# A change to a kernel

A Trainium2 kernel in Tile. Each change is traced through the code before it is run; then its result is given, and at the end why.

## The inputs

From the reference program:

~~~python
D_MODEL = 1024
BATCH = 1
SEQ = 1024
DEPTH = 1
DEC_BATCH = 1
DEC_SEQ = 64
PAST_LEN = 1024
CHUNK = 64
EPS = 1e-6
NEG_INF = -1e30
RET_HEADS = 4
RET_DK = 256
RET_DV = D_MODEL // RET_HEADS
ROPE_BASE = 10000.0
SWA_HEADS = 16
SWA_KV_HEADS = 2
SWA_GROUP = SWA_HEADS // SWA_KV_HEADS
SWA_HD = 64
WINDOW = 128
WIN_CHUNKS = WINDOW // CHUNK
REL_BUCKETS = 32
REL_MAX_DIST = 128
N_MEM = 256
MEM_HEADS = 4
MEM_HD = D_MODEL // MEM_HEADS
D_FF = -(-(8 * D_MODEL) // (3 * 256)) * 256
SPLIT_SIZES = (RET_HEADS * RET_DK, RET_HEADS * RET_DK, RET_HEADS * RET_DV, RET_HEADS * RET_DV,
               SWA_HEADS * SWA_HD, SWA_KV_HEADS * SWA_HD, SWA_KV_HEADS * SWA_HD, D_MODEL, D_MODEL)
SPLIT_OFFS = tuple(int(o) for o in np.cumsum(SPLIT_SIZES)[:-1])
D_IN = sum(SPLIT_SIZES)
kernel_name = 'hybrid_retention_swa_stream_step'
~~~

The reference program's inputs, by name, type and shape:

~~~text
x_prompt: float32 [1, 1024, 1024]
x_sample: float32 [1, 64, 1024]
cache_ret_state: float32 [1, 1, 4, 256, 256]
cache_swa_k: float32 [1, 1, 128, 2, 64]
cache_swa_v: float32 [1, 1, 128, 2, 64]
cache_mem_k: float32 [1, 1, 256, 4, 256]
cache_mem_v: float32 [1, 1, 256, 4, 256]
mem_prompt: float32 [1, 256, 1024]
rel_bias: float32 [32, 16]
g_attn: float32 [1, 1024]
w_in: float32 [1, 1024, 7424]
w_ret_out: float32 [1, 1024, 1024]
w_swa_out: float32 [1, 1024, 1024]
w_mix_out: float32 [1, 1024, 1024]
swa_sinks: float32 [1, 16]
g_cross: float32 [1, 1024]
g_mem: float32 [1, 1024]
w_cq: float32 [1, 1024, 1024]
w_mk: float32 [1, 1024, 1024]
w_mv: float32 [1, 1024, 1024]
w_co: float32 [1, 1024, 1024]
g_ffn: float32 [1, 1024]
w_gate: float32 [1, 1024, 2816]
w_up: float32 [1, 1024, 2816]
w_down: float32 [1, 2816, 1024]
g_final: float32 [1024]
~~~

## The kernel

This version passes the check below. Parts that the changes do not touch are left out, as marked.

~~~python
# ... lines 1 to 5 stand in the diff
import concourse.tile as tile
from concourse import mybir
from concourse.bass_utils import run_bass_kernel_spmd
F32 = mybir.dt.float32
F32R = mybir.dt.float32r
AF = mybir.ActivationFunctionType
ALU = mybir.AluOpType
AX = mybir.AxisListType
PSUM = bass.MemoryType.PSUM
DRAM = bass.MemoryType.DRAM
P = 128
D = 1024
KT = D // P
SEQ = 1024
SMP = 64
T = SEQ + SMP
CH = ((0, 384), (384, 384), (768, 320))
CQ = ((0, 256), (256, 256), (512, 256), (768, 320))
BLK = 256
NBLK = SEQ // BLK
H = 4
NMEM = 256
DFF = 2816
FT = DFF // P
GROUPS = (8, 8, 6)
EPS = 1e-6
NPAIR = 8
NKEY = 192
KC = SEQ + P + SMP
HALF = T // 2
HC = HALF // 2
OPS = ("B11", "T1", "T2", "B21", "T3", "B22", "T4", "B12")
def shape_constants():
    f32 = np.float32
    half = 128
    inv = f32(10000.0) ** (-np.arange(half, dtype=f32) / f32(half))
# ... lines 42 to 46 left out
    same = (i // 64) == (j // 64)
# ... lines 48 to 80 left out
    ctx = ExitStack()
    with tile.TileContext(nc, schedule_with_timeline_sim=True) as tc, ctx:
        Kernel(nc, tc, io, decay).run()
class Ring:
    def __init__(self, pool):
        self.pool, self.next = pool, 0
    def tile(self, name, dt=F32R, slot=None):
        if slot is None:
            slot, self.next = self.next, (self.next + 1) % KT
        return self.pool.tile([P, 2, T], dt, tag=f"slot{slot}", name=name)
class Kernel:
# ... lines 92 to 99 left out
    def split(self, src, hi, lo):
        self.last_cast = self.nc.scalar.copy(hi, src).ins
# ... lines 102 to 105 left out
        raw = room() if room else self.wp.tile([P, 1024], F32, tag="raw", bufs=2, name="raw")
        self.loaded = self.load(raw[:, :blocks * width].rearrange("p (a b) -> p a b", b=width), src)
        return raw
    def unit_parts(self, raw, blocks, width=P):
# ... lines 110 to 117 left out
        return self.wp.tile([P, 2, 512], F32R, tag="wq", bufs=self.wbufs, name="wq")
    def mm3(self, ps, wh, wl, xh, xl, start, stop):
        mm = self.nc.tensor.matmul
        mm(ps, wh, xh, start=start, stop=False)
        mm(ps, wh, xl, start=False, stop=False)
        self.last_mm = mm(ps, wl, xh, start=False, stop=stop).ins
    def dense(self, unit, xs, c0, n):
        ps = self.dense_psum()
        nk = len(xs)
        for k in range(nk):
            self.mm3(ps[:, :n], *unit[k], xs[k][:, 0, c0:c0 + n], xs[k][:, 1, c0:c0 + n], k == 0, k == nk - 1)
        self.run_later()
        return ps[:, :n]
    def run_later(self):
        later, self.later = self.later, []
        for f in later:
            f()
    def weight_ops(self, raws, n=512, skip=()):
        nc = self.nc
        half = [[raws[i][:, j * n:(j + 1) * n] for j in range(2)] for i in range(2)]
        (a11, a12), (a21, a22) = half
        add, sub = ALU.add, ALU.subtract
        w = {}
        def put(name, src):
            if name in skip:
                return
            q = w[name] = self.new_op()
            self.split(src, q[:, 0, :n], q[:, 1, :n])
        tt = nc.gpsimd.tensor_tensor
        put("P1", a11)
        put("P2", a12)
        tt(out=a11, in0=a11, in1=a21, op=sub)
# ... lines 150 to 165 stand in the diff
            for c in range(2):
                cs = slice(c * HC, (c + 1) * HC)
                mm(ps[:, c, :HC], w[:, 0, ks], x[:, 0, cs], start=start, stop=False)
                mm(ps[:, c, :HC], w[:, 0, ks], x[:, 1, cs], start=False, stop=False)
# ... lines 170 to 177 stand in the diff
    def plain_weights(self, raws, n=512):
        w = {}
        for j in range(2):
            for i in range(2):
                q = w[i, j] = self.new_op()
                self.split(raws[i][:, j * n:(j + 1) * n], q[:, 0, :n], q[:, 1, :n])
        return w
    def plain(self, w, x, emit, early=None):
        ps = {}
        def part(i, t, j):
            if j == 0:
                ps[i, t] = self.bank_pair()
            return self.multiply(ps[i, t], w[i, j], x[f"B{j + 1}{t + 1}"], j == 0, j == 1)
        for i, t in ((0, 0), (1, 0), (0, 1)):
            part(i, t, 0)
        if early is not None:
            with self.tc.issue_after(self.last_mm):
                early()
        out = [part(i, 0, 1) for i in range(2)]
        out.append(part(0, 1, 1))
        with self.tc.issue_after(self.last_mm):
            self.run_later()
        for (i, t), o in zip(((0, 0), (1, 0), (0, 1)), out):
            emit(i, t, o, None)
        part(1, 1, 0)
        emit(1, 1, part(1, 1, 1), None)
# ... lines 204 to 221 stand in the diff
        nc.scalar.mul(hi, src, g[:, k:k + 1])
        nc.vector.scalar_tensor_tensor(lo, src, g[:, k:k + 1], hi.bitcast(F32), ALU.mult, ALU.subtract)
    def add_square(self, acc, src, first, pool, n):
        nc = self.nc
        if first:
            nc.scalar.activation(acc, src, AF.Square)
        else:
            sq = pool.tile([P, 384], F32, tag="sq", bufs=1, name="sq")
            nc.scalar.activation(sq[:, :n], src, AF.Square)
            nc.vector.tensor_tensor(out=acc, in0=acc, in1=sq[:, :n], op=ALU.add)
    def rsqrt(self, out, ps, count, root=None, times=None):
        with self.tc.high_priority():
            self.rsqrt_steps(out, ps, count, root, times)
    def rsqrt_steps(self, out, ps, count, root, times):
        nc = self.nc
        np_, n = out.shape
        v = self.np.tile([P, 16], F32, tag="v", bufs=2, name="rs_v")[:np_, :n]
        t = self.np.tile([P, 16], F32, tag="t", bufs=2, name="rs_t")[:np_, :n]
        nc.vector.tensor_scalar(v, ps, 1.0 / count, EPS, ALU.mult, ALU.add)
        nc.scalar.activation(out, v, AF.Sqrt)
        nc.vector.reciprocal(out, out)
        nc.vector.tensor_tensor(out=t, in0=out, in1=out, op=ALU.mult)
        nc.vector.scalar_tensor_tensor(t, t, -0.5, v, ALU.mult, ALU.mult)
        nc.vector.scalar_tensor_tensor(out, t, 1.5, out, ALU.add, ALU.mult)
        if root is not None:
            nc.vector.tensor_tensor(out=root, in0=v, in1=out, op=ALU.mult)
        if times is not None:
            nc.vector.tensor_tensor(out=out, in0=out, in1=times, op=ALU.mult)
    def token_rstd(self, r, squares, spans, count, root=None, times=None):
        ps = self.norm_psum("pt")
        pv = ps[:, :2 * len(spans)].rearrange("p (t two) -> p t two", two=2)
# ... lines 253 to 265 left out
    def spread(self, out, r):
# ... lines 267 to 269 left out
        pb = self.norm_psum("pb")
        for i, (a, w) in enumerate(spans):
            nc.tensor.matmul(pb[:, a:a + w], r[:, i:i + 1].broadcast_to([P, P]), self.ident, start=True, stop=True)
        nc.scalar.copy(out, pb[:, :n])
    def run(self):
        nc, tc, io = self.nc, self.tc, self.io
        with ExitStack() as ctx:
            cp = ctx.enter_context(tc.tile_pool(name="const", bufs=1, reuse_waits="tile"))
            self.np = ctx.enter_context(tc.tile_pool(name="norm", bufs=1, reuse_waits="tile"))
            dp = ctx.enter_context(tc.tile_pool(name="scratch", bufs=1, reuse_waits="tile", space=DRAM))
# ... lines 280 to 284 left out
            self.rstd = cp.tile([P, T], F32, name="rstd")
# ... lines 286 to 304 left out
            with ExitStack() as sctx:
                self.rings = [Ring(sctx.enter_context(tc.tile_pool(name=f"ring{i}", bufs=1, reuse_waits="tile", side="right")))
                              for i in range(2)]
                self.mem = sctx.enter_context(ExitStack())
                with self.weights(5):
                    self.project_phase()
                with self.weights(6):
# ... lines 312 to 315 left out
                    rp = sctx.enter_context(tc.tile_pool(name="rf", bufs=1, reuse_waits="tile", side="right"))
                    self.rstd_f = rp.tile([P, T], F32, name="rstd_f")
                    self.temp = sctx.enter_context(ExitStack())
# ... lines 319 to 322 left out
    def weights(self, bufs):
        self.wbufs = bufs
        with ExitStack() as ctx:
            self.wp = ctx.enter_context(self.tc.tile_pool(name="weights", bufs=2, reuse_waits="tile"))
            yield
    @contextmanager
    def plain_psum(self, **where):
        with ExitStack() as ctx:
            pd = ctx.enter_context(self.tc.tile_pool(name="pd", bufs=3, reuse_waits="tile", space=PSUM, **where))
            self.dense_psum = lambda: pd.tile([P, 512], F32, tag="d", name="pd")
            yield
    def new_b12(self, ctx, **where):
        bp = ctx.enter_context(self.tc.tile_pool(name="b12", bufs=1, reuse_waits="tile", **where))
        self.b12 = bp.tile([P, 4, 2, HALF], F32R, name="b12")
    def start_phase(self, ctx):
# ... lines 338 to 341 left out
        self.ops, self.slots = {}, {}
        self.new_b12(ctx)
        sp = ctx.enter_context(tc.tile_pool(name="sp", bufs=1, reuse_waits="tile"))
        self.early = [sp.tile([P, 2, HC], F32, name=f"early{i}") for i in range(4)]
        xr = lambda: sp.tile([P, HALF], F32, tag="xr", bufs=4, name="xr")
        raws = [self.wp.tile([P, 1024], F32, tag="raw", bufs=2, name="raw") for i in range(2)]
# ... lines 348 to 366 left out
    def token_squares(self):
        nc, tags = self.nc, ("kt", "vb", "ss", "st")
        for t in range(2):
            hs = slice(t * HALF, (t + 1) * HALF)
            for k in range(KT):
                x = self.ra.tile([P, HALF], F32, tag=tags[k % 4], bufs=1, name="xsq")
                self.load(x, self.io["xT"][k, :, hs])
                acc = self.rstd[:, hs]
                nc.scalar.activation(x if k else acc, x, AF.Square)
                if k:
                    nc.vector.tensor_tensor(out=acc, in0=acc, in1=x, op=ALU.add)
    def token_roots(self):
        nc = self.nc
        ps = self.norm_psum("pt")
        pv = ps[:, :18].rearrange("p (t two) -> p t two", two=2)
        for i in range(9):
            w = P if i < 8 else SMP
            nc.tensor.matmul(pv[:w, i, :], self.rstd[:, i * P:i * P + w], self.ones[:, :2], start=True, stop=True)
        self.rsqrt(self.rtok[:, :8], pv[:, :8, 0], D)
        self.rsqrt(self.rtok[:SMP, 8:], pv[:SMP, 8:, 0], D)
    def spread_roots(self):
        for c0, n in ((0, 512), (512, 512), (1024, SMP)):
            pb = self.norm_psum("pb")
# ... lines 390 to 393 left out
            self.nc.scalar.copy(self.rstd[:, c0:c0 + n], pb[:, :n])
    def memory_phase(self, mp):
        nc, tc, io = self.nc, self.tc, self.io
        g_mem = self.gains[:, 4, :]
        mr = self.mem.enter_context(tc.tile_pool(name="mr", bufs=1, reuse_waits="tile", side="right"))
# ... lines 399 to 402 left out
        for k in range(KT):
# ... lines 404 to 406 left out
            if k:
                nc.scalar.activation(x, x, AF.Square)
                nc.vector.tensor_tensor(out=macc, in0=macc, in1=x, op=ALU.add)
# ... lines 410 to 423 left out
        for h in range(2):
            us = [self.unit(io["w_mv"][h, i], 4, 256, room) for i in range(2)]
            for t in range(2):
                ps = self.dense_psum()
                for k in range(KT):
                    x = ms[k][:, :, t * P:(t + 1) * P]
                    self.mm3(ps[:, :256], x[:, 0], x[:, 1], *us[k // 4][k % 4], k == 0, k == KT - 1)
                o = out()
                nc.scalar.mul(o, ps[:, :256], self.mtok[:, t:t + 1])
                self.store(self.d_mv[h, :, t, :], o)
                self.store(io["o_mv"][t * P:(t + 1) * P, h * 256:(h + 1) * 256], o)
            yield
    def bias_table(self):
        nc, io = self.nc, self.io
        t = self.ra.tile([P, BLK + 16], F32, tag="sf", bufs=1, name="table")
        rb = self.ra.tile([P, 2, BLK], F32, tag="o", bufs=1, name="rb")[:16, 0, :]
        table, onehot = t[:32, BLK:], t[:32, :BLK]
        self.load(table, io["rel_bias"])
        self.load(onehot, io["c_onehot"])
        pb = self.norm_psum("pb")
        nc.tensor.matmul(pb[:16, :256], table, onehot, start=True, stop=True)
        nc.vector.tensor_copy(rb, pb[:16, :256])
        self.store(self.d_rb.rearrange("h (i c) -> h i c", c=256), rb.unsqueeze(1).broadcast_to([16, 64, 256]))
        row = self.np.tile([1, 16], F32, tag="row", bufs=1, name="row")
        self.load(row, io["sinks"])
        ps = self.norm_psum("ps")
        nc.tensor.matmul(ps[:, :16], self.ones[:1, :], row, start=True, stop=True)
        for e in range(2):
            rows = slice(e * 64, (e + 1) * 64)
            nc.vector.tensor_copy(self.sinks[rows, :], ps[rows, :16].rearrange("p (a b) -> p a b", b=2)[:, :, e])
    def project_phase(self):
# ... lines 455 to 461 stand in the diff
            first = self.start_phase(sctx)
            stage = self.early
            count = [0]
            half = lambda t: slice(t * HALF, (t + 1) * HALF)
            flat = lambda o: o.rearrange("p b c -> p (b c)")
            def staged():
                count[0] += 1
                return stage[(count[0] - 1) % len(stage)]
            def taken(ps, sb):
                o = staged()
                if sb is None:
                    nc.scalar.copy(o, ps)
                else:
                    nc.vector.tensor_tensor(out=o, in0=ps, in1=sb, op=ALU.add)
# ... lines 476 to 484 stand in the diff
                        r = op.tile([P, HALF], F32, tag="other", bufs=4, name="other")
                        self.load(r, other(i)[:, half(t)])
                        nc.gpsimd.tensor_tensor(out=o, in0=o, in1=r, op=ALU.mult)
                    put(i, t, o)
                cast = self.last_cast
                self.strassen(w, self.ops, emit)
                return cast
            def rotated(w, h, j):
                done = {}
                def emit(i, t, ps, sb):
                    done[i, t] = taken(ps, sb)
                    if (1 - i, t) not in done:
                        return
                    a, b = done[0, t], done[1, t]
                    cos, sin = (rope[:, i, half(t)] for i in range(2))
                    sa, sb = flat(staged()), flat(staged())
                    tt = nc.vector.tensor_tensor
                    tt(out=sa, in0=a, in1=sin, op=ALU.mult)
                    tt(out=sb, in0=b, in1=sin, op=ALU.mult)
                    tt(out=a, in0=a, in1=cos, op=ALU.mult)
                    tt(out=b, in0=b, in1=cos, op=ALU.mult)
                    nc.gpsimd.tensor_tensor(out=a, in0=a, in1=sb, op=ALU.subtract)
                    nc.gpsimd.tensor_tensor(out=b, in0=b, in1=sa, op=ALU.add)
                    self.store(self.d_qkv[j, 2 * h, :, half(t)], a)
                    self.store(self.d_qkv[j, 2 * h + 1, :, half(t)], b)
                self.strassen(w, self.ops, emit)
            def values(w, h, by=self.strassen):
                def emit(i, t, ps, sb):
                    self.store(self.d_qkv[2, 2 * h + i, :, half(t)], taken(ps, sb))
                by(w, self.ops, emit)
            pair = lambda w, h: self.load_ops([io[w][2 * h + i] for i in range(2)])
            def queries(p):
                def put(i, t, o):
                    d = self.d_sq[p, :, :, i, :]
                    r = lambda x: x.rearrange("p (c q) -> p c q", q=64)
                    if t == 0:
                        self.store(d[:, 0:8, :], r(o[:, :512]))
                        self.store(d[:, 8, 0:32], o[:, 512:])
                    else:
                        self.store(d[:, 8, 32:64], o[:, :32])
                        self.store(d[:, 9:17, :], r(o[:, 32:]))
                return put
            values(first, 0, self.plain)
            first = pair("w_k", 0)
            sctx.close()
            stage, count = self.stage_tiles(), [0]
            with ExitStack() as rctx:
                self.ra = rctx.enter_context(tc.tile_pool(name="ra", bufs=1, reuse_waits="tile"))
                rope = self.ra.tile([P, 2, T], F32, name="rope")
                for t in range(2):
                    self.load(rope[:, :, half(t)], io["c_rope"][:, :, half(t)])
                for h in range(H):
                    rotated(pair("w_k", h) if h else first, h, 1)
# ... lines 538 to 552 left out
            op = ctx.enter_context(tc.tile_pool(name="op", bufs=1, reuse_waits="tile"))
            mp = ctx.enter_context(tc.tile_pool(name="mp", bufs=1, reuse_waits="tile"))
            self.dense_psum = lambda: self.norm_psum("pd")
            memory = self.memory_phase(mp)
            project(self.load_ops((io["w_sk"], io["w_sv"])), lambda i, t, o: self.store(self.d_skv[i, :, half(t)], o))
            project(pair("w_sq", 3), queries(3))
            steps = [0, 0, 0, 0, 1, 2, 2, 2, 3, 3, 2, 0]
            for idx, w, act in ((1, "w_ga", AF.Sigmoid), (0, "w_rg", AF.Silu), (2, "w_gb", AF.Sigmoid)):
                for m in range(0, KT, 2):
                    store = nc.scalar.dma_start if idx else self.store
                    put = lambda i, t, o, idx=idx, m=m, store=store: store(self.d_gate[idx][m + i, :, half(t)], o)
                    other = None if idx else lambda i, m=m: self.d_ret[m + i]
                    with tc.issue_after(project(pair(w, m // 2), put, act, other)):
# ... lines 566 to 592 left out
    def retention(self, h):
        nc, io = self.nc, self.io
        mm = nc.tensor.matmul
# ... lines 596 to 603 left out
        for b in range(NBLK):
# ... lines 605 to 634 left out
            for jt, first, a, n in ((0, 0, 0, BLK), (1, P, BLK, BLK - P)):
                nc.vector.scalar_tensor_tensor(sf[:, a:a + n], pss[:, jt, first:], self.rtok[:, 2 * b + jt:2 * b + jt + 1],
# ... lines 637 to 644 left out
            if b == 0:
                state = new("state")
                nc.scalar.copy(state, pkv)
            else:
                nc.vector.scalar_tensor_tensor(state, state, g256, pkv, ALU.mult, ALU.add)
            po = self.bank("po")
            for it in range(2):
                for jt in range(it + 1):
                    at = slice((it + jt) * P, (it + jt + 1) * P)
                    self.mm3(po[:, it, :], ss[:, 0, at], ss[:, 1, at], vb[:, 0, jt, :], vb[:, 1, jt, :],
# ... lines 655 to 677 left out
        for dt in range(2):
            mm(pss[:SMP, 0, :SMP], kf[:, dt, :], qf[:, dt, :], start=dt == 0, stop=dt == 1)
# ... lines 680 to 683 left out
        for dt in range(2):
            mm(po[:SMP, 0, :], qf[:, dt, :], s0[:, dt, :], start=dt == 0, stop=False)
        mm(po[:SMP, 0, :], sf[:SMP], kv[:SMP, 1, :], start=False, stop=True)
        pkv = self.bank("pkvs")
        for dt in range(2):
            mm(pkv[:, dt, :], kv[:SMP, 0, dt * P:(dt + 1) * P], kv[:SMP, 1, :], start=True, stop=True)
        nc.vector.scalar_tensor_tensor(s0, s0, g64, pkv, ALU.mult, ALU.add)
        self.store(io["o_rss"][h].rearrange("(t p) e -> p t e", p=P), s0)
        self.ret_out(h, po, 8, SEQ, SMP)
    def ret_out(self, h, po, t0, c0, n):
# ... lines 694 to 700 left out
        nc.scalar.copy(o[:w, :nt], po[:w, :nt])
# ... lines 702 to 716 left out
            raw = self.wp.tile([P, 1024], F32, tag="raw", bufs=2, name="raw")
# ... lines 718 to 740 left out
    def in_order(self, emit):
        with self.tc.issue_after(self.last_mm):
            return emit()
    def pieces(self, unit, xs, c0, n):
        ps = self.dense_psum()
        nk = len(xs)
        for k in range(nk):
            x = xs[k][:, :, c0:c0 + n]
# ... lines 749 to 752 left out
    def swa(self, ctx, fill):
        nc, tc, io = self.nc, self.tc, self.io
        if True:
            sw = self.sw = ctx.enter_context(tc.tile_pool(name="sw", bufs=5, reuse_waits="tile"))
            pw = ctx.enter_context(tc.tile_pool(name="pw", bufs=1, reuse_waits="tile", space=PSUM))
            mm = nc.tensor.matmul
            flat = [t.rearrange("p a b -> p (a b)") for t in self.ring_tiles(0, KT, "swin", F32)]
            kT, vT = flat[0][:, :KC], flat[5][:, :KC]
            bias = flat[2][:, :NPAIR * NKEY].rearrange("p (a b) -> p a b", b=NKEY)
            sinks = self.sinks
            qTs = [t[:, :16 * 2 * 64].rearrange("p (i c e) -> p i c e", i=4, c=4) for t in (flat[1], flat[7])]
            vts = [flat[4][:, i * P:(i + 1) * P] for i in range(17)] + [flat[0][:, KC + i * P:KC + (i + 1) * P] for i in range(3)]
            self.lds = [t[:, i * 384:(i + 1) * 384] for t in (flat[3], flat[6]) for i in range(5)]
# ... lines 766 to 784 left out
            def values(lo):
                if lo not in vtok:
# ... lines 787 to 790 left out
                    nc.scalar.copy(vt[:n, :], pt[:n, :P])
# ... lines 792 to 800 left out
            def scores(c, hf):
# ... lines 802 to 806 left out
                for i in range(2):
                    for v in range(2):
                        self.last_mm = mm(pss[:, v, i * NKEY:i * NKEY + nk], qT[rows[v], 2 * hf + i, c % 4, :],
# ... lines 810 to 816 left out
                if nk == NKEY:
                    fl = lambda x: x.rearrange("p v i n -> p v (i n)")
                    nc.vector.scalar_tensor_tensor(fl(t), pss[:, :, :2 * NKEY], 0.125, fl(bs[:, :, hf]), ALU.mult, ALU.add)
                else:
                    for v in range(2):
                        nc.vector.scalar_tensor_tensor(t[:, v, :, :nk], ps[:, v, :, :nk], 0.125, bs[:, v, hf, :, j0:],
                                                       ALU.mult, ALU.add)
# ... lines 824 to 828 left out
                nc.vector.tensor_tensor(out=es, in0=snk, in1=nm, op=ALU.add)
# ... lines 830 to 833 left out
                nc.vector.tensor_tensor(out=den, in0=den, in1=es, op=ALU.add)
# ... lines 835 to 839 left out
            def turn(c, hf):
# ... lines 841 to 845 left out
                for k0 in range(0, nk, P):
# ... lines 847 to 851 left out
                    if len(parts) == 0:
                        nc.scalar.copy(pT[:n, :], pp[:n, :])
# ... lines 854 to 857 left out
            def weigh(c, hf):
# ... lines 859 to 862 left out
                for j, (val, pT, n) in enumerate(parts):
                    for v in range(2):
                        self.last_mm = mm(po[rows[v], hf * 256:(hf + 1) * 256], val[:n, rows[v]], pT[:n, v * 256:(v + 1) * 256],
# ... lines 866 to 911 left out
    def filler(self):
        nc, tc, io = self.nc, self.tc, self.io
        if True:
# ... lines 915 to 944 left out
            for m in range(KT):
                u = self.unit(io["w_ret_out"][m], KT)
                for c0, n in CH:
                    g = ld()
                    self.load(g[:, :n], self.d_gate[1][m, :, c0:c0 + n])
                    for ps in self.pieces(u, rets, c0, n):
                        if ps is None:
# ... lines 952 to 955 left out
    def merge_swa(self):
        nc, tc, io = self.nc, self.tc, self.io
        with ExitStack() as ctx:
            bp = ctx.enter_context(tc.tile_pool(name="bq", bufs=2, reuse_waits="tile"))
            pn = ctx.enter_context(tc.tile_pool(name="pnb", bufs=1, reuse_waits="tile", space=PSUM))
            self.norm_psum = lambda name: pn.tile([P, 512], F32, tag="n", name=name)
# ... lines 962 to 970 left out
            for m, u, (c0, n) in self.m_major(unit("w_swa_out"), CH, lead=2):
# ... lines 972 to 976 left out
                nc.vector.tensor_tensor(out=a[:, :n], in0=a[:, :n], in1=g[:, :n], op=ALU.add)
                self.split(a[:, :n], mixs[m][:, 0, c0:c0 + n], mixs[m][:, 1, c0:c0 + n])
            self.xs = self.ring_tiles(0, KT, "xc")
            for m, u, (c0, n) in self.m_major(unit("w_mix_out"), CH):
# ... lines 981 to 984 left out
                nc.vector.tensor_tensor(out=x, in0=ps, in1=x, op=ALU.add)
                self.store(self.d_h[0][m, :, c0:c0 + n], x)
                acc = self.rstd[:, c0:c0 + n]
                self.gained(self.xs[m], c0, n, x, self.gains[:, 1, :], m)
                self.add_square(acc, x, m == 0, bp, n)
                if m == KT - 1:
                    root = self.root[:, c0 // 384, :]
                    self.later.append(lambda acc=acc, root=root: self.to_rstd(acc, acc, root=root))
    def cross_phase(self):
        nc, tc, io = self.nc, self.tc, self.io
        mm = nc.tensor.matmul
        with ExitStack() as ctx:
            cp = ctx.enter_context(tc.tile_pool(name="cp", bufs=1, reuse_waits="tile"))
            pc = ctx.enter_context(tc.tile_pool(name="pc", bufs=1, reuse_waits="tile", space=PSUM))
            self.norm_psum = lambda name: pc.tile([P, 512], F32, tag="t", name=name)
# ... lines 1000 to 1012 left out
            def attend(h):
# ... lines 1014 to 1023 left out
                for c0, n in CQ:
                    ps = [self.dense(us[i], self.xs, c0, n) for i in range(2)]
                    qf = t2("qf")
                    for i in range(2):
                        nc.vector.tensor_tensor(out=qf[:, i, :], in0=ps[i][:, :256], in1=self.rstd[:, c0:c0 + 256], op=ALU.mult)
                    qs = cp.tile([P, 2, 2, 256], F32R, tag="qs", bufs=2, name="cqs")
                    self.split(qf, qs[:, 0], qs[:, 1])
                    if n > 256:
                        qsm = cp.tile([P, 2, SMP], F32, tag="qsm", bufs=1, name="qsm")
                        for i in range(2):
                            nc.vector.tensor_tensor(out=qsm[:, i, :], in0=ps[i][:, 256:n], in1=self.rstd[:, SEQ:T], op=ALU.mult)
# ... lines 1035 to 1060 left out
                for dt in range(2):
                    mm(pss[:SMP, 0, :], qsm[:, dt, :], ck[:, dt, :], start=dt == 0, stop=dt == 1)
# ... lines 1063 to 1070 left out
                for dt in range(2):
                    for kt in range(2):
                        mm(po[:, dt, :SMP], cv[:, kt, dt * P:(dt + 1) * P], pT[:, kt, :], start=kt == 0, stop=kt == 1)
# ... lines 1074 to 1079 left out
    def cross_out_phase(self):
        nc, tc, io = self.nc, self.tc, self.io
        with ExitStack() as ctx:
            cq = ctx.enter_context(tc.tile_pool(name="cq", bufs=1, reuse_waits="tile"))
            ctx.enter_context(self.plain_psum(side="right"))
            pn = ctx.enter_context(tc.tile_pool(name="pnc", bufs=1, reuse_waits="tile", space=PSUM, side="right"))
            self.norm_psum = lambda name: pn.tile([P, 512], F32, tag="n", name=name)
# ... lines 1087 to 1091 left out
            for m, u, (c0, n) in self.m_major(units, CH, tail=2):
# ... lines 1093 to 1098 left out
                nc.vector.tensor_tensor(out=x, in0=ps, in1=x, op=ALU.add)
                self.store(self.d_h[1][m, :, c0:c0 + n], x)
                acc = self.rstd_f[:, c0:c0 + n]
                nc.vector.scalar_tensor_tensor(self.xg[m][:, c0:c0 + n], x, self.gains[:, 2, m:m + 1],
                                               self.rstd[:, c0:c0 + n], ALU.mult, ALU.mult)
                self.add_square(acc, x, m == 0, cq, n)
                if m == KT - 1:
                    root = self.root[:, c0 // 384, :]
                    def first(acc=acc, root=root):
                        rs.append(self.some_rstd(acc, times=root))
                    norms.append((first, lambda acc=acc, i=len(norms): self.spread(acc, rs[i])))
# ... lines 1110 to 1121 left out
        ring, slots = self.slots[name]
# ... lines 1123 to 1131 left out
        self.nc.vector.tensor_tensor(out=out, in0=a, in1=b, op=ALU.subtract)
        self.put_op(name, k, out)
    def operands_early(self):
        self.op_tiles(0, ("B11", "T1"))
        b12 = self.ops["B12"] = [self.b12[:, k] for k in range(4)]
        qs = [self.quarters(k) for k in range(4)]
        for k in range(4):
            self.put_op("B11", k, qs[k][0])
        for k in range(4):
            self.put_op("B12", k, qs[k][1])
    def first_sums(self):
        for k in range(4):
            b11, b12, _, _ = self.quarters(k)
            self.put_sum("T1", k, b12, b12, b11)
    def operands_late(self, sums=None):
        self.op_tiles(1, ("B21", "B22", "T2", "T3"))
        qs = [self.quarters(k) for k in range(4)]
        for k, (b11, b12, b21, b22) in enumerate(qs):
            self.put_op("B21", k, b21)
        for k, (b11, b12, b21, b22) in enumerate(qs):
            self.put_op("B22", k, b22)
        if sums is not None:
            sums()
        for k, (b11, b12, b21, b22) in enumerate(qs):
            self.put_sum("T2", k, b12, b22, b12)
        for k, (b11, b12, b21, b22) in enumerate(qs):
            self.put_sum("T3", k, b11, b12, b11)
        self.op_tiles(0, ("T4",))
        for k, (b11, b12, b21, b22) in enumerate(qs):
            self.put_sum("T4", k, b21, b21, b12)
    def ffn_phase(self):
# ... lines 1163 to 1170 stand in the diff
                self.hp = gctx.enter_context(tc.tile_pool(name="fg", bufs=4, reuse_waits="tile"))
                self.gate_up([(f0 + j, f0 + g // 2 + j) for f0, g in zip(starts, GROUPS) for j in range(g // 2)])
            self.yp = ctx.enter_context(tc.tile_pool(name="fd", bufs=1, reuse_waits="tile"))
            self.down(starts)
    def gate_up(self, pairs):
        nc, io = self.nc, self.io
        pair = lambda w, fs: self.load_ops([io[w][f] for f in fs])
        first = self.plain_weights(self.load_raws([io["w_gate"][f] for f in pairs[0]]))
        self.operands_late()
        stage = self.stage_tiles()
        r = [self.rstd_f[:, t * HALF:(t + 1) * HALF].rearrange("p (b c) -> p b c", b=2) for t in range(2)]
        later_gates = {(i, t): stage[2 * i + t] for i in range(2) for t in range(2)}
        gates = {it: self.hl.tile([P, HALF], F32, tag="hl", name="g0").rearrange("p (b c) -> p b c", b=2) for it in later_gates}
        flat = lambda h: h.rearrange("p b c -> p (b c)")
        self.ahead = {}
        for n, fs in enumerate(pairs):
            h = {}
            if n == len(pairs) - 1:
                for name in ("B11", "B21"):
                    self.ahead[name, 0] = list(self.fetch(name, 0))
            def save(name, src, n=n):
                self.store(self.d_op[OPS.index(name), n], src)
            def gate(i, t, ps, sb):
                g = gates[i, t]
                if sb is not None:
                    nc.vector.tensor_tensor(out=g, in0=ps, in1=sb, op=ALU.add)
                nc.vector.tensor_tensor(out=g, in0=ps if sb is None else g, in1=r[t], op=ALU.mult)
                nc.scalar.activation(g, g, AF.Silu)
# ... lines 1199 to 1206 stand in the diff
                if (i, t) == (0, 1):
                    save("B12", o)
                else:
                    save({(0, 0): "B11", (1, 1): "B22", (1, 0): "B21"}[i, t], o)
                if (i, t) == (0, 1):
                    t1, t2, t3 = new(), new(), new()
                    tt(out=t1, in0=o, in1=h[0, 0], op=ALU.subtract)
                    save("T1", t1)
                    tt(out=t2, in0=h[1, 1], in1=t1, op=ALU.subtract)
                    save("T2", t2)
                    tt(out=t3, in0=h[1, 1], in1=o, op=ALU.subtract)
                    save("T3", t3)
                    h["T2"] = t2
                if (i, t) == (1, 0):
                    t4 = new()
                    tt(out=t4, in0=o, in1=h["T2"], op=ALU.subtract)
                    save("T4", t4)
            if n:
                gates = later_gates
                self.strassen(pair("w_gate", fs), self.ops, gate)
            else:
                self.plain(first, self.ops, gate, self.last_roots)
            if n == 1:
                self.temp.close()
                more = self.temp.enter_context(self.tc.tile_pool(name="hl2", bufs=6, reuse_waits="tile", side="right"))
                self.pools = (self.hl, self.hl, more, more, more) * 2
            w = pair("w_up", fs)
            if n == len(pairs) - 1:
                self.refill = lambda name: self.turn(name, 0)
            self.strassen(w, self.ops, up)
        self.refill = None
    def turn(self, name, group):
        if name == "T4":
            self.slots["B12"] = self.slots["T4"]
# ... lines 1241 to 1243 left out
    def turn_last(self, name):
        if name not in ("B21", "T4"):
# ... lines 1246 to 1258 left out
    def down(self, starts):
# ... lines 1260 to 1264 left out
        half = lambda m, t: y[m][:, t * HALF:(t + 1) * HALF]
        def add(m, i, t, ps, sb):
            v = half(m + i, t).rearrange("p (b c) -> p b c", b=2)
            if ps is not None:
                nc.vector.tensor_tensor(out=v, in0=ps, in1=v, op=ALU.add)
            if sb is not None:
                nc.gpsimd.tensor_tensor(out=v, in0=sb, in1=v, op=ALU.add)
        begun = set()
        def complete(m, c0, n):
            acc, o = self.rstd[:, c0:c0 + n], y[m][:, c0:c0 + n]
            if c0 not in begun:
                begun.add(c0)
                nc.scalar.activation(acc, o, AF.Square)
            else:
                sq = self.hl.tile([P, HALF], F32, tag="hl", name="sq")[:, :n]
                nc.scalar.activation(sq, o, AF.Square)
                nc.vector.tensor_tensor(out=acc, in0=acc, in1=sq, op=ALU.add)
# ... lines 1282 to 1284 left out
        for gi, g in enumerate(GROUPS):
            last = gi == len(GROUPS) - 1
            f0, n = starts[gi], g * P // 2
            for m in range(0, KT, 2):
                def emit(i, t, ps, sb, m=m):
                    add(m, i, t, ps, sb)
                    if last and t == 1:
                        complete(m + i, HALF, HALF)
                raws = [self.wp.tile([P, 1024], F32, tag="raw", bufs=2, name="raw") for i in range(2)]
                for i in range(2):
                    load_half(raws[i][:, :2 * n], m + i, f0, f0 + g)
                if m == KT - 4 and not last:
                    for name in ("B11", "B21" if gi == 0 else "T2"):
                        self.ahead[name, gi + 1] = list(self.fetch(name, gi + 1))
                if gi == 0:
                    for i in range(2):
                        self.load(y[m + i], self.d_h[1][m + i])
                if m == 0 and not last:
                    self.plain(self.plain_weights(raws, n), self.ops, emit)
                    for name in ("T2", "T1", "T3", "T4"):
                        self.load_operand(name, gi)
                else:
                    w = self.weight_ops(raws, n, ("P2", "P4") if last else ())
                    if m == KT - 2 and not last:
                        self.refill = lambda name, gi=gi: self.turn(name, 1) if gi == 0 else self.turn_last(name)
                    self.strassen(w, self.ops, emit, last)
                    self.refill = None
                    if m == 0:
                        for name in ("B21", "T4"):
                            self.load_operand(name, gi)
                if last and m == KT - 4:
                    nc.scalar.activation(self.root[:, 0, :1], self.rstd[:, HALF:HALF + 1], AF.Sqrt)
        rest = []
        for m in range(0, KT, 2):
            raw = self.wp.tile([P, 1024], F32, tag="raw", bufs=2, name="raw")
            for i in range(2):
                load_half(raw[:, i * n:(i + 1) * n], m + i, f0 + g // 2, f0 + g)
            ring, slots = self.slots["B11" if m < 4 else "T1"]
            q = self.rings[ring].tile("wb", slot=slots[m // 2 % 2])
            self.split(raw[:, :2 * n], q[:, 0, :2 * n], q[:, 1, :2 * n])
# ... lines 1325 to 1331 stand in the diff
                    self.mm3(ps, q[:, 0, ks], q[:, 1, ks], x[:, 0], x[:, 1], k == 0, k == len(xs) - 1)
                v = y[m][:, c0:c0 + HC]
                nc.vector.tensor_tensor(out=v, in0=ps, in1=v, op=ALU.add)
                complete(m, c0, HC)
            if c0 == 0:
                self.final_norm(HALF, HALF)
                self.final_scale(y, HALF, HALF)
            self.final_norm(c0, HC)
        for c0 in (0, HC):
            self.final_scale(y, c0, HC)
    def final_norm(self, c0, n):
        nc = self.nc
        acc = self.rstd[:, c0:c0 + n]
        spans = self.spans(n)
        with self.tc.high_priority():
            r = self.np.tile([P, 5], F32, tag="rf", bufs=2, name="rs_f")[:, :len(spans)]
            self.token_rstd(r, [acc], spans, D)
            for a, b in ((0, 2), (2, 5)) if n > 512 else ((0, len(spans)),):
                pb = self.norm_psum("pb")
                a0, a1 = spans[a][0], spans[b - 1][0] + P
                for i in range(a, b):
                    at = spans[i][0] - a0
                    nc.tensor.matmul(pb[:, at:at + P], r[:, i:i + 1].broadcast_to([P, P]), self.ident, start=True, stop=True)
                nc.scalar.copy(acc[:, a0:a1], pb[:, :a1 - a0])
    def final_scale(self, y, c0, n):
        for k in range(KT):
            o = y[k][:, c0:c0 + n]
            self.nc.vector.tensor_tensor(out=o, in0=o, in1=self.rstd[:, c0:c0 + n], op=ALU.mult)
            self.store(self.io["o_y"][k, :, c0:c0 + n], o)
def tiles(w):
    k, m = w.shape
# ... lines 1363 to 1366 left out
def kernel(**inputs):
# ... lines 1368 to 1377 left out
    part = [w[:, offs[i]:offs[i + 1]] for i in range(9)]
    arr["w_q"] = tiles(part[0])
    arr["w_k"] = tiles(part[1])
    arr["w_v"] = tiles(part[2])
    arr["w_rg"] = tiles(part[3])
    arr["w_sq"] = tiles(part[4].reshape(D, 2, 8, 64).transpose(0, 2, 1, 3).reshape(D, D))
    arr["w_sk"] = tiles(part[5])[0]
    arr["w_sv"] = tiles(part[6])[0]
    arr["w_ga"] = tiles(part[7])
    arr["w_gb"] = tiles(part[8])
# ... lines 1388 to 1401 left out
    io = {k: nc.dram_tensor(k, v.shape, mybir.dt.from_np(v.dtype), kind="ExternalInput").ap() for k, v in arr.items()}
# ... lines 1403 to 1406 left out
    for k, s in outs.items():
        io[k] = nc.dram_tensor(k, s, F32, kind="ExternalOutput").ap()
# ... lines 1409 to 1422 left out
~~~

## The check

Each version is built for the chip and then run in the instruction-level simulator with its race detector on. The run must end, and the outputs must be finite and agree with the reference within bounds. A version can fail by a data race, a semaphore race, a deadlock, NaN or inf, wrong values, a read of memory that it has not written, or a refusal by the build. The simulator fills memory that was never written with NaN and refuses most reads of bytes that still belong to an earlier tile. Tile gives a tile its slot at its first write; tiles of one tag take their slots in the order in which the code first writes them, while other ready work may be reordered; a deadlock over slots is found when the kernel is built.

## Change 1, to the kernel above

~~~diff
--- before.py
+++ after.py
@@ -1,5 +1,6 @@
 import math
 from contextlib import ExitStack, contextmanager
+from functools import partial
 import numpy as np
 import concourse.bacc as bacc
 import concourse.bass as bass
@@ -150,16 +151,21 @@
         tt(out=a21, in0=a21, in1=a22, op=add)
         put("P7", a11)
         tt(out=a11, in0=a22, in1=a11, op=sub)
-        put("P6", a11)
-        put("P5", a21)
+        for name in ("P5", "P6") if skip else ("P6", "P5"):
+            put(name, a21 if name == "P5" else a11)
         tt(out=a12, in0=a12, in1=a11, op=sub)
         put("P3", a12)
         put("P4", a22)
         return w
-    def bank_pair(self):
-        return self.ps.tile([P, 2, 512], F32, tag="q", name="pq")
-    def multiply(self, ps, w, xs, first=True, last=True):
-        mm = self.nc.tensor.matmul
+    def bank_pair(self, at=None):
+        if at is None:
+            at, self.next_pair = self.next_pair, (self.next_pair + 1) % self.pairs
+        return self.ps.tile([P, 2, 512], F32, tag=f"q{at % self.pairs}", bufs=1, name="pq")
+    def bank_pairs(self, ctx, n):
+        self.pairs, self.next_pair = n, 0
+        self.ps = ctx.enter_context(self.tc.tile_pool(name="ps", bufs=1, reuse_waits="tile", space=PSUM))
+    def multiply(self, ps, w, xs, first=True, last=True, read=False):
+        mm = partial(self.nc.tensor.matmul, skip_group_check=read)
         for k, x in enumerate(xs):
             ks = slice(k * P, (k + 1) * P)
             start, stop = first and k == 0, last and k == len(xs) - 1
@@ -170,8 +176,8 @@
             for c in range(2):
                 self.last_mm = mm(ps[:, c, :HC], w[:, 1, ks], x[:, 0, c * HC:(c + 1) * HC], start=False, stop=stop).ins
         return ps[:, :, :HC]
-    def product(self, w, x, name, operand):
-        ps = self.multiply(self.bank_pair(), w[name], x[operand])
+    def product(self, w, x, name, operand, ps, first=True, last=True):
+        ps = self.multiply(ps, w[name], x[operand], first, last, not (first and last))
         if self.refill is not None:
             self.refill(operand)
         return ps
@@ -204,18 +210,32 @@
     def strassen(self, w, x, emit, part=False):
         nc = self.nc
         u1, u2, u3, u5 = (self.fp.tile([P, 2, HC], F32, tag=t, bufs=1, name=t) for t in ("u1", "u2", "u3", "u5"))
-        add = lambda out, a, b: nc.vector.tensor_tensor(out=out, in0=a, in1=b, op=ALU.add)
-        ps = self.product(w, x, "P1", "B11")
+        a = self.next_pair
+        self.next_pair = (a + 1) % self.pairs
+        acc, e = self.bank_pair(a), None
+        more = a + (1 if self.pairs == 3 or part else 3)
+        ps = self.product(w, x, "P1", "B11", acc, last=False)
         self.run_later()
-        nc.scalar.copy(u1, ps)
-        emit(0, 0, None if part else self.product(w, x, "P2", "B21"), u1)
-        add(u2, self.product(w, x, "P6", "T2"), u1)
-        add(u5, self.product(w, x, "P5", "T1"), u2)
-        ps = self.product(w, x, "P7", "T3")
-        add(u3, ps, u2)
-        emit(1, 1, ps, u5)
-        emit(0, 1, self.product(w, x, "P3", "B22"), u5)
-        emit(1, 0, None if part else self.product(w, x, "P4", "T4"), u3)
+        if part:
+            emit(0, 0, ps, None)
+            e = self.product(w, x, "P5", "T1", self.bank_pair(a + 2))
+        else:
+            nc.scalar.copy(u1, ps)
+            emit(0, 0, self.product(w, x, "P2", "B21", self.bank_pair(a + 1)), u1)
+        nc.scalar.copy(u2, self.product(w, x, "P6", "T2", acc, False, False))
+        if not part:
+            e = self.product(w, x, "P5", "T1", self.bank_pair(a + 2))
+        nc.vector.tensor_tensor(out=u5, in0=e, in1=u2, op=ALU.add)
+        if part:
+            emit(0, 1, self.product(w, x, "P3", "B22", self.bank_pair(more)), u5)
+        ps = self.product(w, x, "P7", "T3", acc, False, part)
+        nc.scalar.copy(u3, ps)
+        emit(1, 1, e, u3)
+        if part:
+            emit(1, 0, ps, None)
+        else:
+            emit(0, 1, self.product(w, x, "P3", "B22", self.bank_pair(more)), u5)
+            emit(1, 0, self.product(w, x, "P4", "T4", acc, False, True), None)
     def gained(self, dst, c0, n, src, g, k):
         nc = self.nc
         hi, lo = dst[:, 0, c0:c0 + n], dst[:, 1, c0:c0 + n]
@@ -455,7 +475,7 @@
         nc, tc, io = self.nc, self.tc, self.io
         with ExitStack() as ctx:
             self.fp = ctx.enter_context(tc.tile_pool(name="fa", bufs=1, reuse_waits="tile"))
-            self.ps = ctx.enter_context(tc.tile_pool(name="psa", bufs=3, reuse_waits="tile", space=PSUM))
+            self.bank_pairs(ctx, 3)
             self.pr = ctx.enter_context(tc.tile_pool(name="pr", bufs=2, reuse_waits="tile", space=PSUM))
             self.norm_psum = lambda name: self.pr.tile([P, 512], F32, tag="r", name=name)
             sctx = ctx.enter_context(ExitStack())
@@ -476,9 +496,15 @@
                 return flat(o)
             def project(w, put, act=None, other=None):
                 def emit(i, t, ps, sb):
-                    o = taken(ps, sb)
-                    (nc.vector if act is not None else nc.gpsimd).tensor_tensor(
-                        out=o, in0=o, in1=self.rstd[:, half(t)], op=ALU.mult)
+                    if sb is None:
+                        o = staged()
+                        nc.vector.tensor_tensor(out=o, in0=ps, op=ALU.mult,
+                                                in1=self.rstd[:, half(t)].rearrange("p (b c) -> p b c", b=2))
+                        o = flat(o)
+                    else:
+                        o = taken(ps, sb)
+                        (nc.vector if act is not None else nc.gpsimd).tensor_tensor(
+                            out=o, in0=o, in1=self.rstd[:, half(t)], op=ALU.mult)
                     if act is not None:
                         nc.scalar.activation(o, o, act)
                     if other is not None:
@@ -1163,8 +1189,8 @@
         nc, tc, io = self.nc, self.tc, self.io
         with ExitStack() as ctx:
             self.hl = ctx.enter_context(tc.tile_pool(name="hl", bufs=4, reuse_waits="tile"))
-            self.ps = ctx.enter_context(tc.tile_pool(name="pst", bufs=4, reuse_waits="tile", space=PSUM))
-            self.norm_psum = lambda name: self.ps.tile([P, 2, 512], F32, tag="q", name=name)[:, 0, :]
+            self.bank_pairs(ctx, 4)
+            self.norm_psum = lambda name: self.bank_pair(self.next_pair)[:, 0, :]
             starts = [sum(GROUPS[:i]) for i in range(len(GROUPS))]
             self.fp = ctx.enter_context(tc.tile_pool(name="fu", bufs=1, reuse_waits="tile"))
             with ExitStack() as gctx:
@@ -1199,8 +1225,9 @@
                 nc.gpsimd.tensor_tensor(out=g, in0=g, in1=r[t], op=ALU.mult)
             def up(i, t, ps, sb, h=h, save=save, n=n):
                 o = stage[4 + 2 * i + t]
-                nc.vector.tensor_tensor(out=o, in0=ps, in1=sb, op=ALU.add)
-                nc.vector.tensor_tensor(out=o, in0=o, in1=gates[i, t], op=ALU.mult)
+                if sb is not None:
+                    nc.vector.tensor_tensor(out=o, in0=ps, in1=sb, op=ALU.add)
+                nc.vector.tensor_tensor(out=o, in0=ps if sb is None else o, in1=gates[i, t], op=ALU.mult)
                 h[i, t] = o = flat(o)
                 new = lambda: self.hp.tile([P, HALF], F32, tag="ht", name="ht")
                 tt = (nc.gpsimd if n < len(pairs) - 1 else nc.vector).tensor_tensor
@@ -1325,7 +1352,7 @@
             rest += [(m + i, q[:, :, i * n:(i + 1) * n], self.ops[("B21", "T4")[i]]) for i in range(2)]
         for c0 in (0, HC):
             for m, q, xs in rest:
-                ps = self.ps.tile([P, 2, 512], F32, tag="q", name="pq")[:, 0, :HC]
+                ps = self.bank_pair()[:, 0, :HC]
                 for k, x in enumerate(xs):
                     ks = slice(k * P, (k + 1) * P)
                     x = x.rearrange("p a (b c) -> p a b c", b=2)[:, :, c0 // HC]
~~~

### Trace

1. Hunks in diff order.
 - Import of `partial`.
 - `weight_ops`: order of the `P5` and `P6` puts, tag `wq`.
 - `bank_pair`, `bank_pairs`: tag `q` becomes `q0..q(n-1)` with `bufs=1`, picked by `next_pair`.
 - `multiply`, `product`: `skip_group_check`, explicit `ps`, `first`, `last`.
 - `strassen`: P1, P6, P7, P4 accumulate in one PSUM pair `acc`; `u1,u2,u3,u5` are refilled differently; some emits now pass `sb=None`.
 - `project_phase`: 3 pairs; `project` takes `sb=None`.
 - `ffn_phase`: 4 pairs; `norm_psum` takes the next pair.
 - `up`: takes `sb=None`. The rest loop of `down` uses `bank_pair()`.

2. Algebra of the non-part path. The old code had u1=P1, u2=P6+u1, u5=P5+u2, u3=P7+u2. Its outputs were 00=P2+u1, 11=P7+u5, 01=P3+u5, 10=P4+u3. The new code reads `acc` after P1 (u1), after P6 (P1+P6=u2) and after P7 (u3). Output 11 is `e`+u3 = P5+P1+P6+P7, equal to P7+u5. Output 01 is P3+u5. Output 10 is `acc` after P4 = u3+P4. All four agree.

3. Algebra of the part path. `weight_ops` skipped P2 and P4, and the old emits passed None for those products. The new 00 is `acc`=P1 with sb None, and 10 is `acc` after P7 with sb None. Order: P1, P5, P6, P3, P7. At emit 01, u5=P5+u2 already exists. At emit 11, e=P5 is unchanged and u3 is fresh. Correct.

4. Does the accumulation carry across products? P1 calls `multiply(ps, ..., True, False, True)`: `start` is true at k=0 for c=0 and for c=1. The tile is [P,2,512] fp32, so each c is its own 2 KiB bank, cleared once. The second `mm` of each c has start=False. P6 has `first=False`, so start is false throughout and the bits from P1 are set over the same columns `[:HC]`, 272 of 512. The PSUM page of the Trainium skill says a matmul without `first_mm` adds where the bit is set, that ScalarE reads do not change bits, and that a synchronised read in mid-group is allowed. No other tile occupies those two banks while `acc` lives.

5. Group check: P1 has (True, False), P6 (False, False), P7 (False, part), P4 (False, True). `not (first and last)` is true for each, so every matmul on the open group carries `skip_group_check=True`. P2, P3 and P5 have (True, True) and keep the ordinary check, as does `plain`, whose pairs are read only after j=1. Stop is set on the last k of P4 (non-part) or of P7 (part).

6. Is the read of `acc` ordered before the next accumulation? `nc.scalar.copy(u1, ps)` reads the tile that P6 writes, and `emit(0,0,ps,None)` reads it through VectorE in `add`. Both accesses name the same tile, so Tile places the write-after-read wait, which also keeps the PE off the bank during the read. P7 after the copy to u2, and P4 after the copy to u3, go the same way.

7. Pair rotation with 3 pairs, first call, a=0: acc=q0, P2=q1, P5=q2, P3 (`more`=a+1)=q1. P3 on q1 waits only for emit(0,0), which reads P2 and u1, both produced earlier. q2 is held until emit(1,1), after P7, and nothing else asks for q2 in between. Next call, a=1: acc=q1 waits for emit(0,1) of the first call; P2=q2 waits for emit(1,1); P5=q0 waits for the emit(1,0) read. All are earlier in code. Third call, a=2, is the same shift. No circular wait.

8. With 4 pairs, non-part: a, a+1, a+2, a+3, all distinct. With part: `more`=a+1, P5=a+2, acc=a, also distinct. The next call starts on a+1, whose earlier user has its reader already emitted. The last groups in `down` (m=0,2,4,6) follow this.

9. `plain` with 4 pairs at `gate_up` start: (0,0)=q0, (1,0)=q1, (0,1)=q2, next_pair=3. `early` calls `norm_psum`, giving q3 without advancing. Could several norm tiles be needed at once? `final_norm` shows the use: the `pt` tile ends with the rsqrt reads before `pb` is written, and each `pb` ends with its copy. `spread` is one tile too. The body of `last_roots` is left out, but its printed helpers take one tile at a time. Then `part(1,1,0)` takes q3 after the norm tiles. In `values(first, 0, self.plain)` with 3 pairs, the fourth product returns to q0 after emit(0,0). Closed.

10. `run_later` inside `strassen` comes after `next_pair=a+1`, so a norm tile lands on a+1, not on the live `acc`. P2 (or P3 in part) follows it there in code order. In `down`, `final_norm(HALF, HALF)` has n=544 and takes a pt and two pb tiles, all on the pair that `bank_pair()` would give next, serially. The rest loop uses 8 tiles per c0 over 4 tags; each is read by the add into `v`.

11. PSUM total: 3 pairs are 6 banks plus `pr` 2 banks, 8 in all. The ffn has 4 pairs, 8 banks. Unchanged. One hidden spot: `self.bank` of `retention` is left out, so whether it draws from `self.ps` under some tag is not visible; nothing is concluded from it.

12. Weight slots: put order non-part is P1,P2,P7,P6,P5,P3,P4, as before; use order P1,P2,P6,P5,P7,P3,P4, as before. With 5 slots, P3 replaces P1 and P4 replaces P2, each already used. Part: puts P1,P7,P5,P6,P3 fill five slots; uses P1,P5,P6,P3,P7. The following call's puts wait for uses earlier in code. `P5` still takes a21 and `P6` a11, both before `a12 - a11`.

13. `refill` fires per product in the order B11,B21,T2,T1,T3,B22,T4, as before. For part, `m == KT - 2 and not last` keeps it None, so the new part order moves no operand slot.

14. Emit consumers with sb None at (1,0). `taken` copies through ScalarE. `project` multiplies ps [P,2,272] by rstd [P,544] viewed as [P,2,272]: one PSUM input, on VectorE. It calls `staged()` once, as `taken` does. `gate` already tests sb. `up` now tests it. `add` tests both. GpSimd gets no `ps`: its operands are all SBUF. Emit order non-part stays 00,11,01,10, so `up` finds h[0,0] and h[1,1] at (0,1). Part emits 00,01,11,10; `complete` runs for (0,1) first, and `begun` is met at m=0 with i=0, so the Square writes the accumulator before the adds.

15. In the part path u1 is allocated and never written. A slot is given at first write, so it takes none, and nothing reads it. u2, u3 and u5 are written before every read in both paths.

16. Weighing: no printed line gives a race, a stale read or a cycle. The riskiest new access is the ScalarE and VectorE read of the open `acc` group followed by further accumulation; the shared tile dependency, the retained written bits and `skip_group_check=read` close it. What remains open is hidden users of the pair pool. The forecast is a pass.

Verdict before the run: it passes the check (chance of passing: 82 in 100).

### Result

The version passed the check. It also gave the right result on a Trainium2 chip.

## Why change 1 passed

A near version deadlocked:

~~~text
DeadlockException: Deadlock detected!
Tile pq_16951 (needed by I-16952, InstMatmult from kernel.py::291) is waiting for a slot of tag 'q0' of pool 'ps' (bufs=1); all of that tag's slots are held by pq_16790.
Tile pq_16956 (needed by I-16957, InstMatmult from kernel.py::291) is waiting for a slot of tag 'q1' of pool 'ps' (bufs=1); all of that tag's slots are held by pq_16815.
Tile pq_16970 (needed by I-16971, InstMatmult from kernel.py::173) is waiting for a slot of tag 'q2' of pool 'ps' (bufs=1); all of that tag's slots are held by pq_16840.
[cut]
~~~

From that version to this one (the hunks that bear on the fault; 7 others are left out):

~~~diff
--- before.py
+++ after.py
@@ -1190,5 +1191,5 @@
             self.hl = ctx.enter_context(tc.tile_pool(name="hl", bufs=4, reuse_waits="tile"))
             self.bank_pairs(ctx, 4)
-            self.norm_psum = lambda name: self.bank_pair()[:, 0, :]
+            self.norm_psum = lambda name: self.bank_pair(self.next_pair)[:, 0, :]
             starts = [sum(GROUPS[:i]) for i in range(len(GROUPS))]
             self.fp = ctx.enter_context(tc.tile_pool(name="fu", bufs=1, reuse_waits="tile"))
~~~

The easiest place to break was the shared pair pool in `plain`. Its first three products hold q0, q1 and q2 until `emit` reads them, while norm tiles come from the same tags. `self.norm_psum = lambda name: self.bank_pair(self.next_pair)[:, 0, :]` leaves `next_pair` at 3, so every norm tile there uses q3.

The near version's `bank_pair()` advanced. Its holders, pq_16790, pq_16815 and pq_16840, are 25 ids apart, which is one tile plus 4 × 2 × 3 = 24 matmuls. They are the three open products of `plain`. pq_16951 and pq_16956 are likely `spread` tiles from `run_later`: five ids apart fits one tile, three matmuls and a copy. Nine more ids, three per `gate`, lead to pq_16970, likely `part(1, 1, 0)` on q2.

`gate` multiplies by `r`, a view of `rstd_f`, which `spread` writes. So `spread` waits for a slot that only `gate` frees, and `gate` waits for `spread`. The printed code and the message give this rule; the body of `last_roots` is left out.

The seven other hunks between the two versions are not printed; the message speaks only of slots.

The trace in hindsight. The forecast was right. Step 9 decided it: `norm_psum` gives "q3 without advancing" while q0 to q2 are held, though it did not see that `gate` needs `rstd_f` from `spread`, which makes advancing fatal. Step 16 ranked the open accumulation as riskiest; the near run stopped at the norm tiles.

One detail of step 7 is off: by the printed calls, `values(first, 0, self.plain)` takes four pairs before any `strassen`, so the first call starts at a=1, not a=0. The rotation is the same from any start, so its conclusion holds. 

Steps 9, 11 and 16 rested partly on left-out bodies: `last_roots`, `bank`, hidden pool users. The pass settles those doubts for the build and the simulator, and the reported correct chip run agrees. Reads of the open group in steps 4 and 5 also held in both.

To carry over. When helper tiles share rotating single-slot PSUM tags with open accumulators, list the tags held at each helper call. Check that the holder of the tag that the helper takes has no reader that needs that helper's output.
